# A change to a kernel

A Trainium2 kernel in raw Bass. Each change is traced through the code before it is run; then its result is given, and at the end why.

## The inputs

From the reference program:

~~~python
D_MODEL = 1024
BATCH = 1
SEQ = 1024
DEPTH = 2
GRID_W = 64
CTX_LEN = 256
EPS = 1e-6
POOL_GROUPS = 4
POOL_WINDOWS = (2, 4, 8, 16)
POOL_WIDTH = D_MODEL // 4
POOL_GROUP_DIM = POOL_WIDTH // POOL_GROUPS
HEAD_DIM = 128
N_Q_HEADS = (D_MODEL - POOL_WIDTH) // HEAD_DIM
N_KV_HEADS = 2
ATT_WIDTH = N_Q_HEADS * HEAD_DIM
KV_WIDTH = N_KV_HEADS * HEAD_DIM
Q_BLOCK = 128
ROPE_THETA = 10000.0
ROPE_FREQS = HEAD_DIM // 4
EVEN_SPLITS = (POOL_WIDTH, 2 * POOL_WIDTH, 2 * POOL_WIDTH + ATT_WIDTH,
               2 * POOL_WIDTH + ATT_WIDTH + KV_WIDTH, 2 * POOL_WIDTH + ATT_WIDTH + 2 * KV_WIDTH)
EVEN_IN = 2 * POOL_WIDTH + 2 * ATT_WIDTH + 2 * KV_WIDTH
EVEN_MIX = POOL_WIDTH + ATT_WIDTH
HY_ORDER = 2
HY_WIDTH = 3 * D_MODEL // 4
HY_EMB = 33
HY_BANDS = (HY_EMB - 1) // 2
HY_HIDDEN = 64
HY_DECAY_TARGET = 1e-2
HY_FAST_DECAY = 0.3
HY_SLOW_DECAY = 1.5
FN_WIDTH = D_MODEL - HY_WIDTH
ODD_IN = (HY_ORDER + 2) * HY_WIDTH + 2 * FN_WIDTH
ODD_MIX = HY_WIDTH + FN_WIDTH
def setup_inputs(seed=0):
    out = dict(first_inputs(seed))
    for name, value in second_inputs(seed + 1).items():
        if name != "x":
            out[name + "_2"] = value
    return out
def setup_inputs(seed=0):
    import zlib
    import numpy as np
    out = dict(_drawn_inputs(seed))
    spreads = {}
    factors = {'ctx': 8.0,
     'c_ctx': 5.512,
     'b_mod': 5.807,
     'norm_g': 2.7,
     'pool_scale': 5.599,
     'q_norm_g': 8.0,
     'k_norm_g': 8.0,
     'hy_conv_b': 8.0,
     'hy_b1': 7.104,
     'hy_b2': 5.239,
     'hy_freq': 8.0,
     'ssm_a_re_2': 200.0,
     'ssm_a_im_2': 28.344,
     'ssm_log_dt_2': 30.288,
     'ssm_b_re_2': 39.384,
     'ssm_b_im_2': 39.648,
     'ssm_c_re_2': 39.376,
     'ssm_c_im_2': 39.736}
    for name, (base, spread) in spreads.items():
        noise = np.random.default_rng([zlib.crc32(name.encode()), seed]).standard_normal(out[name].shape)
        drawn = base * np.exp(spread * noise) if base else spread * noise
        out[name] = jnp.asarray(drawn.astype(out[name].dtype))
    for name, factor in factors.items():
        out[name] = (out[name] * factor).astype(out[name].dtype)
    return out
~~~

## The kernel

This version passes the check below. Parts that the changes do not touch are left out, as marked.

~~~python
from contextlib import ExitStack
import numpy as np
import concourse.bass as bass
from concourse import mybir
F32 = mybir.dt.float32
F32R = mybir.dt.float32r
BF16 = mybir.dt.bfloat16
ALU = mybir.AluOpType
ACT = mybir.ActivationFunctionType
AX_X = mybir.AxisListType.X
P = 128
D = 1024
T = 1024
H = 512
KB = D // P
CTX = 256
N_HEADS, N_KV, HD = 6, 2, 128
# ... lines 18 to 24 left out
RMS_EPS, LN_EPS = 1e-6, 1e-5
# ... lines 26 to 63 left out
PLAN = plan()
VECS = {}
for _name, _n in (("cond", 16), ("b_mod", 48), ("norm_g", 16), ("pool_scale", 2), ("q_g", 1), ("k_g", 1),
                  ("conv_w", 54), ("conv_b", 18), ("hy_b1", 1), ("hy_b2", 1), ("hy_freq", 1), ("final_g", 8),
                  ("ln_mix_g", 16), ("ln_mix_b", 16), ("ln_ffn_g", 16), ("ln_ffn_b", 16),
                  ("pick", 2)):
# ... lines 70 to 79 left out
def _build(nc, ctx, ins, out, stop):
    def sb(name, words):
        return ctx.enter_context(nc.sbuf_tensor(name, [P, words], F32))
    def sem(name):
        return ctx.enter_context(nc.semaphore(name))
    with ExitStack() as f32_use:
        XT_ = f32_use.enter_context(nc.sbuf_tensor("resid", [P, KB * T], F32))
# ... lines 87 to 90 left out
        HT_ = first_use.enter_context(nc.sbuf_tensor("hidden", [P, KB * T], F32))
        AR = first_use.enter_context(nc.sbuf_tensor("arena", [P, 29184], F32))
    with ExitStack() as second_use:
        def parts(name, shape):
            return second_use.enter_context(nc.sbuf_tensor(name, [P] + shape, F32R))
# ... lines 96 to 99 left out
    HHI = ctx.enter_context(nc.sbuf_tensor("hidden_high", [P, FB, H], F32R))
# ... lines 101 to 103 left out
    HLO = ctx.enter_context(nc.sbuf_tensor("hidden_low", [P, FB, H], F32R))
    XLO = ctx.enter_context(nc.sbuf_tensor("x_low", [P, KB, H], F32R))
    HIDF = sb("hidden_temps", 3 * H)
    RINV = sb("rinv", T)
    SQ = sb("squares", 2 * H)
    IDENT = sb("ident", P)
    ONES = sb("ones", P)
    VEC = sb("vectors", N_VECS)
    MOD = sb("mods", 96)
    PS = ctx.enter_context(nc.psum_tensor("banks", [P, 8, H], F32))
    def ar(at, words, pattern=None, **kw):
        v = AR[:, at:at + words]
        return v.rearrange(pattern, **kw) if pattern else v
    def three(t, blocks, width):
        return t[:, 0:blocks * width].rearrange("p (k t) -> p k t", k=blocks)
    XT, HT = three(XT_, KB, T), three(HT_, KB, T)
# ... lines 120 to 146 left out
    def wait_tile(eng, st, j, it=None, tiles=0):
        eng.wait_ge(w_full[slot(st, j)], span(16 * loads(st, j), it, 16 * tiles // RING) if it is not None
                    else 16 * loads(st, j))
    def wait_sums(eng, st, j, it=None, tiles=0):
        eng.wait_ge(w_done[slot(st, j)], span(loads(st, j), it, tiles // RING) if it is not None
                    else loads(st, j))
    def wait_pair(eng, st, n, it=None, outs=0):
# ... lines 154 to 160 left out
    def wait_done(eng, done):
        for s, v in done:
            eng.wait_ge(s, v)
# ... lines 164 to 167 left out
    def round_ahead(a, st, j, it=None, tiles=0):
        g = st.t0 + j + 2
        if g - 2 >= G0:
            wait_sums(a, st, j, it, tiles)
        a.wait_ge(w_full[g % RING], span(16 * (g // RING + 1), it, 16 * tiles // RING))
        nc.scalar.activation(WP[:, g % 2, 0, :], WR[:, (g % RING) * TILE:(g % RING + 1) * TILE],
                             ACT.Identity).then_inc(w_hi, 1)
# ... lines 175 to 178 left out
    def split_tile(p, st, j, bank, srcs, at, width, it=None, tiles=0, ks=range(KB), first=True, last=True,
                   block=None):
# ... lines 181 to 203 left out
    S = []
    n_sem = {key: sem("n_" + key) for key in ("sq_ready", "sq_free", "summed", "mean_in", "centred", "spread_in",
                                              "root", "scaled", "shifted")}
    n_count = dict.fromkeys(n_sem, 0)
    def norm_stage(name, src, dst, tokens, eps, gain, shift, after, rinv=None,
                   early=None, seg_in=None, filler=None, parts=False):
# ... lines 210 to 220 left out
        St.done = [(n_sem[key], n_count[key]) for key in ("shifted", "root", "scaled") if uses[key]]
# ... lines 222 to 229 left out
                    mm.then_inc(n_sem["sq_free"], 1)
# ... lines 231 to 236 left out
                                 bias=EPS(eps)).then_inc(n_sem["root"], 1)
# ... lines 238 to 247 left out
                                         ACT.Square).then_inc(n_sem["sq_ready"], 1)
# ... lines 249 to 268 left out
                                                   rinv[:, a:a + w], ALU.mult, ALU.mult).then_inc(n_sem["scaled"], 1)
# ... lines 270 to 274 left out
                                           ALU.mult).then_inc(n_sem["scaled"], 1)
# ... lines 276 to 279 left out
        def reciprocal(v_, link, i):
            a, w = segs[i]
            wait(v_, "root", i + 1)
            link(nc.vector.reciprocal(rinv[:, a:a + w], rinv[:, a:a + w]))
# ... lines 284 to 326 left out
    def EPS(e):
        return EPSV[:, 0:1] if e == RMS_EPS else EPSV[:, 1:2]
# ... lines 329 to 334 left out
    CT = ar(A_Q, KB * CTX, "p (k t) -> p k t", k=KB)
    COS, SIN = ar(A_S0, T), ar(A_S0 + T, T)
    QN, RT = A_S0 + 2 * T, A_S0 + 2 * T + 2 * H
    CTN = ar(A_S0 + 2 * T + 4 * H, KB * CTX, "p (k t) -> p k t", k=KB)
# ... lines 339 to 360 left out
        done = [(mod_done, 2)]
# ... lines 362 to 445 left out
    done = norm_stage("n_ctx", CT, CTN, CTX, RMS_EPS, lambda k: mod(0, 1, k, 1), lambda k: mod(0, 0, k, 1),
                      Setup.done, rinv=ar(A_AG, CTX), early=CTX_EARLY, filler=Setup.between(2))
# ... lines 448 to 468 left out
    SEGS = []
# ... lines 470 to 474 left out
    N_ROT = sum(s[3] for s in SEGS)
# ... lines 476 to 490 left out
        after = ctx_done + [(h_lo, KB), (mod_done, 3)]
        done = pairs_done(PLAN["ev_in"], 20) + [(e_head, N_ROT), (pool_mix, 2), (e_qn, len(SEGS))]
# ... lines 493 to 737 left out
    UNITS = N_HEADS * (T // P)
# ... lines 739 to 743 left out
        after = EvIn.done
        done = [(a_o, UNITS), (pme, 4)]
        def cycles(eng, fn, link=None, per=0):
# ... lines 747 to 910 left out
        done = pairs_done(PLAN["ev_out"], 8) + [(mod_done, 4)]
# ... lines 912 to 959 left out
    done = EvOut.done
    spill = nc.dram_tensor("resid_spill", (D, T), F32, kind="Internal").ap().rearrange("(k p) t -> p k t", p=P)
    spilled, unspilled = sem("spilled"), sem("unspilled")
# ... lines 963 to 1034 left out
        done = [(hp_sin, 2)] + h1_done
# ... lines 1036 to 1082 left out
        done = pairs_done(PLAN["fn_in"], 4) + [(f_out, 2)]
# ... lines 1084 to 1182 left out
    ZS = ar(B_ZS, 2048, **blocks8)
# ... lines 1184 to 1208 left out
    class Hyena(Stage):
        name = "od_in"
        st = PLAN["od_in"]
        done = pairs_done(PLAN["od_in"], 30)
# ... lines 1213 to 1276 left out
        def pe(p):
# ... lines 1278 to 1332 left out
            def inverse(n, mb):
# ... lines 1334 to 1337 left out
                for tb in range(8):
                    for ty in range(2):
                        mm = nc.tensor.matmul(PS[:, 4 + tb // 2, (tb % 2) * 256:(tb % 2 + 1) * 256],
# ... lines 1341 to 1343 left out
                                              skip_group_check=True)
# ... lines 1345 to 1394 left out
        def act(a, link):
            st = Hyena.st
            wait_done(a, Fourier.done)
            def raw(x):
# ... lines 1399 to 1404 left out
                nc.scalar.activation(UC, bank2(pair(st, s)), ACT.Identity, scale=vec("conv_w", 3 * blk + 1),
                                     bias=vec("conv_b", blk))
# ... lines 1407 to 1503 left out
        def dve(v, link):
# ... lines 1505 to 1531 left out
            def scale(n):
# ... lines 1533 to 1565 left out
            def spectrum(n, mb):
                y, k = YF[mb], KSP[mb]
                both(ZS, y)
                zc, zs, kc, ks, lo, hi = ZS[:, 0:4], ZS[:, 4:8], k[:, 0:4], k[:, 4:8], y[:, 0:4], y[:, 4:8]
# ... lines 1570 to 1650 left out
    CK, NC = 8, T // 8
    NG, NP_, QP = 64, 32, 8
    PARITY_BANKS = ((0, 0), (2, 1), (1, 8), (3, 9))
    u_dram = nc.dram_tensor("s5_in", (D, CK, NC), F32, kind="Internal").ap()
    y_dram = nc.dram_tensor("s5_out", (D, CK, NC), F32, kind="Internal").ap()
    cl_dram = nc.dram_tensor("s5_cl", (4, P, QP * 288), F32, kind="Internal").ap()
    e_dram = nc.dram_tensor("s5_e", (4, P, 2 * T), F32, kind="Internal").ap()
# ... lines 1658 to 1662 left out
    s5_r, u_out, u_in, s5_zero, s5_un = (sem("s5_" + x) for x in ("r", "u_out", "u_in", "zero", "un"))
    s5_cl, s5_e, s5_vb, s5_k, s5_km, s5_tp = (sem("s5_" + x) for x in ("cl", "e", "vb", "k", "km", "tp"))
    s5_vt, s5_vbt, s5_v, s5_vr, s5_st, s5_y, s5_ye = (sem("s5_" + x) for x in
                                                     ("vt", "vbt", "v", "vr", "st", "y", "ye"))
    y_out, y_in, s5_hi, s5_part, x_home = (sem("s5_" + x) for x in ("y_out", "y_in", "hi", "part", "x_home"))
    cl_shape = dict(pattern="p (i j n h) -> p i j n h", i=2, j=QP, n=9)
    e_shape = dict(pattern="p (i j c) -> p i j c", i=2, j=QP)
    class S5Prep:
        EPH = [ar(16384 + 2048 * i, 2048, **e_shape) for i in range(2)]
# ... lines 1672 to 1674 left out
        CL = ar(22016, QP * 288, **cl_shape)
        TMP = ar(24320, QP * 144)
        BB = ar(25472, 1024, "p (i j h) -> p i j h", i=2, j=NP_)
# ... lines 1678 to 1730 left out
        def coefficients(v, link):
# ... lines 1732 to 1749 left out
            S5Prep.cmul(link, S5Prep.BB[:, 0], S5Prep.BB[:, 1], CFR.unsqueeze(2).broadcast_to(sh),
                        CFI.unsqueeze(2).broadcast_to(sh), S5Prep.BC[:, 0], S5Prep.BC[:, 1],
# ... lines 1752 to 1775 left out
        def doubled(link, e, js, n, width):
            tt, k = nc.vector.tensor_tensor, 1 << n
            w = [S5Prep.WL[:, i, n, js].unsqueeze(2).broadcast_to([P, width, k]) for i in range(2)]
            t = S5Prep.TMP[:, 0:width * k].rearrange("p (j c) -> p j c", j=width)
            S5Prep.cmul(link, e[:, 0, :, k:2 * k], e[:, 1, :, k:2 * k], e[:, 0, :, 0:k], e[:, 1, :, 0:k], w[0], w[1], t)
        def powers_c(v, link, q):
            tt, CL = nc.vector.tensor_tensor, S5Prep.CL
            j0 = q * QP
            sh = [P, QP, 9, 16]
            pw = [S5Prep.PWR[:, i, :, j0:j0 + QP].rearrange("p n j -> p j n").unsqueeze(3).broadcast_to(sh)
                  for i in range(2)]
            cc = [S5Prep.BC[:, 2 + i, j0:j0 + QP, :].unsqueeze(2).broadcast_to(sh) for i in range(2)]
            if q:
                v.wait_ge(pre_kept, 48 + 16 * q)
            tmp = S5Prep.TMP.rearrange("p (j n h) -> p j n h", j=QP, n=9)
            link(tt(CL[:, 0], pw[0], cc[0], ALU.mult))
            link(tt(tmp, pw[1], cc[1], ALU.mult))
            link(tt(CL[:, 0], CL[:, 0], tmp, ALU.add))
            link(tt(CL[:, 1], pw[0], cc[1], ALU.mult))
            link(tt(tmp, pw[1], cc[0], ALU.mult))
            tt(CL[:, 1], CL[:, 1], tmp, ALU.subtract).then_inc(pre_made, 1)
        def phases(v, link, q):
            js, e = slice(q * QP, (q + 1) * QP), S5Prep.EPH[q % 2]
            if q == 2:
                v.wait_ge(pre_kept_e, 32)
            for i in range(2):
                link(nc.vector.tensor_copy(e[:, i, :, 0:16], S5Prep.PHASE0[:, i, js, :]))
            for n in range(4, 7):
                S5Prep.doubled(link, e, js, n, QP)
            nc.vector.memset(FLAG[:, 0:1], 0.0).then_inc(pre_made, 1)
    VB = [ar(2048 * q, 2048, "p (i j s h) -> p i j s h", i=2, j=QP, s=CK) for q in range(4)]
    EPH = [ar(12800, 2048, **e_shape), ar(0, 2048, **e_shape)]
    MAGC = [SQ[:, :].rearrange("p (j c) -> p j c", j=QP), ar(2048, T, "p (j c) -> p j c", j=QP)]
    PWR = ar(8192, 576, "p (i n j) -> p i n j", i=2, n=9)
    VBT = ar(8192, 2048, "p (j i n) -> p j i n", j=QP, i=2)
# ... lines 1811 to 1824 stand in the diff
        done = pairs_done(PLAN["od_out"], 8)
        base = dict(n_count)
        def waits(eng, key, n):
            eng.wait_ge(n_sem[key], OdOut.base[key] + n)
        def pool(g, link):
            wait_done(g, Hyena.done)
            g.dma_start(PWR, pw_dram.rearrange("p (i n j) -> p i n j", i=2, n=9)).then_inc(s5p_in, 16)
            for i in range(2):
                g.dma_start(BB[i], bb_dram[:, i, :].rearrange("p (j h) -> p j h", j=NP_)).then_inc(s5p_in, 16)
            g.dma_start(M8_, m8_dram).then_inc(s5p_in, 16)
            g.dma_start(DSKIP, ins["s5_skip"]).then_inc(s5p_in, 16)
            for q in range(2):
                g.dma_start(CLS[q], cl_dram[q].rearrange("p (i j n h) -> p i j n h", i=2, j=QP, n=9)).then_inc(s5_cl, 16)
            g.dma_start(EPH[0], e_dram[0].rearrange("p (i j c) -> p i j c", i=2, j=QP)).then_inc(s5_e, 16)
# ... lines 1839 to 1846 stand in the diff
            for n in range(8):
# ... lines 1848 to 1869 stand in the diff
                a.wait_ge(evicted[pair(st, n)], (st.n0 + n) // 2 + 1)
                if n >= 2:
                    OdOut.waits(a, "sq_free", n - 1)
                nc.scalar.activation(SQ[:, :] if n else ACC_SQ, HT[:, n, :], ACT.Square).then_inc(n_sem["sq_ready"], 1)
                if n >= 4 and n % 2 == 0:
                    a.wait_ge(u_out, 16 * (n // 2 - 1))
                nc.scalar.activation(R[n // 2 % 2][:, n % 2, :].rearrange("p (s c) -> p s c", s=CK),
                                     HT[:, n, :].rearrange("p (c s) -> p s c", s=CK), ACT.Identity,
                                     scale=vec("final_g", n)).then_inc(s5_r, 1)
                if n == 6:
                    a.wait_ge(s5_vb, 4)
                    S5.turned_out(a, 0)
# ... lines 1882 to 1891 stand in the diff
            v.wait_ge(unspilled, 48)
            for n in range(8):
# ... lines 1894 to 1900 stand in the diff
                    nc.vector.tensor_tensor(ACC_SQ, ACC_SQ, SQ[:, :], ALU.add).then_inc(n_sem["sq_free"], 1)
# ... lines 1902 to 1908 stand in the diff
        done = [(s5_part, KB)]
        def sp(s):
            E0 = PLAN["od_out"].t0
            def load(e):
                s.wait_ge(w_done[e % RING], e // RING)
                s.dma_start(W[:, e % RING], ins["weights"][e].rearrange("p (k n) -> p k n", k=KB)
                            ).then_inc(w_full[e % RING], 16)
            def inputs_out(q):
                s.wait_ge(s5_r, 2 * (q + 1))
                if q:
                    s.wait_ge(u_out, 16 * q)
# ... lines 1920 to 1928 stand in the diff
                                u_dram[2 * q * P:2 * (q + 1) * P, t, :].rearrange("(g h) c -> h g c", h=16)
# ... lines 1930 to 1993 stand in the diff
            sh = [P, QP, CK, 16]
            pw = [PWR[:, i, 0:CK, j0:j0 + QP].rearrange("p n j -> p j n")[:, :, ::-1].unsqueeze(3)
                  .broadcast_to(sh) for i in range(2)]
            bb = [BB[i][:, j0:j0 + QP, :].unsqueeze(2).broadcast_to(sh) for i in range(2)]
            t4, to = RINV[:, :].rearrange("p (j s h) -> p j s h", j=QP, s=CK), VB[q]
            v.wait_ge(s5p_in, 112)
            link(tt(t4, pw[1], bb[1], ALU.mult))
            link(tt(to[:, 0], pw[0], bb[0], ALU.mult))
            link(tt(to[:, 0], to[:, 0], t4, ALU.subtract))
            link(tt(t4, pw[1], bb[0], ALU.mult))
# ... lines 2004 to 2013 stand in the diff
            link(tt(RV[:, 1], ps[1], er, ALU.mult))
# ... lines 2015 to 2023 stand in the diff
                                                  RV[:, i].rearrange("p j c -> p (j c)"), 0.0,
                                                  ALU.mult, ALU.add))
            link(tt(RV[:, 0], TV[:, 1], ei, ALU.mult))
            link(tt(RV[:, 1], TV[:, 0], ei, ALU.mult))
            if q:
                v.wait_ge(s5_y, 4 * q)
            o = [STT_[:, i, :, 1:NC + 1] for i in range(2)]
            link(tt(o[0], TV[:, 0], er, ALU.mult))
            link(tt(o[1], TV[:, 1], er, ALU.mult))
            link(tt(o[0], o[0], RV[:, 0], ALU.subtract))
            tt(o[1], o[1], RV[:, 1], ALU.add).then_inc(s5_st, 1)
        def dve(v, link):
            tt = nc.vector.tensor_tensor
            def low(k):
                v.wait_ge(s5_hi, k + 1)
                if k == 3:
                    v.wait_ge(s5_y, 16)
                tt(PTA[:, 1, k, :].rearrange("p (c t) -> p c t", t=CK), HT[:, k, :].rearrange("p (t c) -> p c t", t=CK),
# ... lines 2042 to 2071 stand in the diff
            for b in range(4):
                a.wait_ge(s5_vt, 4 * q + b + 1)
                nc.scalar.activation(VBT[:, 2 * b:2 * b + 2], PS[:, 4 + b, :].rearrange("p (j i n) -> p j i n", j=2, i=2),
                                     ACT.Identity).then_inc(s5_vbt, 1)
        def act(a, link):
            def kernels(q):
                if q:
                    a.wait_ge(s5_tp, 16 * CK * q)
                for n, (b, g0) in enumerate(PARITY_BANKS):
                    a.wait_ge(s5_k, 4 * q + n + 1)
                    nc.scalar.activation(KM[0:16, g0:g0 + 7:2, :], PS[0:16, b, :].rearrange("p (g n) -> p g n", g=4),
                                         ACT.Identity).then_inc(s5_km, 1)
            def results(q):
                for n, (b, g0) in enumerate(PARITY_BANKS):
                    a.wait_ge(s5_y, 4 * q + n + 1)
                    nc.scalar.activation(XT_[:, :].rearrange("p (g c) -> p g c", c=NC)[:, 16 * q + g0:16 * q + g0 + 7:2, :],
# ... lines 2088 to 2112 stand in the diff
            p.wait_ge(s5_vb, q + 1)
            for n in range(16):
                j, i = n // 2, n % 2
                mm = nc.tensor.transpose(PS[:, 4 + n // 4, (n % 4) * P:(n % 4 + 1) * P],
# ... lines 2117 to 2143 stand in the diff
                for j in range(QP):
                    for i in range(2):
                        for par in range(2):
                            lo, g = 64 * par, 2 * j + par
                            mm = nc.tensor.matmul(PS[lo:lo + 64, 4 + 2 * i + j // 4, (j % 4) * NC:(j % 4 + 1) * NC],
                                                  VBT[:, j, i, lo:lo + 64],
                                                  XT_[:, (16 * q + g) * NC:(16 * q + g + 1) * NC],
# ... lines 2151 to 2168 stand in the diff
                        for par in range(2):
                            lo = 64 * par
                            mm = nc.tensor.matmul(o(j, par), CL[lo:lo + 64, i, j, 1:CK + 1, :].rearrange("p n h -> p (n h)"),
                                                  STT_[lo:lo + 64, i, j, 0:NC], start=False, stop=(i == 1),
# ... lines 2173 to 2190 stand in the diff
    ZP = PTB[:, :, :, :].rearrange("p a k t -> p (a k t)").rearrange("p (g q k t) -> p g q k t", g=2, q=2, k=KB)
    class Glu(Stage):
        name = "glu"
        st = PLAN["glu"]
        done = [(z_part, KB)]
        def banks(j):
            return pair(PLAN["glu"], j) + 2 * (j // 2 % 2)
        def pe(p):
            st = Glu.st
            with p.Fori(0, st.tiles // 4) as it:
                for j in range(4):
                    p.wait_ge(evicted[pair(st, j)], span((st.n0 + j) // 2 - 1, it, 2))
                    split_tile(p, st, j, 2 * Glu.banks(j), [PTA[:, 0], PTA[:, 1]], 0, T, it, 4,
                               block=(lambda k: p.wait_ge(s5_part, k + 1)) if j == 0 else
                               (lambda k: p.wait_ge(s5_ye, 16)) if j == 2 else None)
        def act(a, link):
            st = Glu.st
            wait_done(a, [(s5_part, 1)])
            for j in range(st.tiles):
                round_ahead(a, st, j)
                if j > 0 and j % 2:
# ... lines 2212 to 2214 left out
                    if b == 1:
                        OdOut.waits(a, "scaled", KB)
                    nc.scalar.activation(SG[b % 2], bank2(Glu.banks(j)),
                                         ACT.Sigmoid).then_inc(evicted[pair(st, j)], 1)
        def dve(v, link):
            st = Glu.st
            for b in range(KB):
# ... lines 2222 to 2225 left out
                hi, lo = (ZP[:, ::-1, q, b, :] for q in range(2))
# ... lines 2227 to 2229 left out
                nc.vector.tensor_tensor(lo, g, hi.bitcast(F32), ALU.subtract).then_inc(z_part, 1)
# ... lines 2231 to 2233 left out
    class HalfNorm:
        USES = {"summed": KB, "mean_in": 1, "centred": KB, "sq_ready": KB, "sq_free": KB - 1, "spread_in": 1,
                "root": 1, "scaled": KB, "shifted": KB}
# ... lines 2237 to 2243 left out
        def wait(self, eng, key, n):
            eng.wait_ge(n_sem[key], self.base[key] + n)
        def x(self, k):
            return XT[:, k, self.cols]
        def pe_mean(self, p):
            self.wait(p, "summed", KB)
            nc.tensor.matmul(self.mean, ONES[:, :], SUM, start=True, stop=True).then_inc(n_sem["mean_in"], 1)
        def pe_spread(self, p):
            self.wait(p, "sq_free", KB - 1)
            nc.tensor.matmul(self.spread, ONES[:, :], SPREAD, start=True, stop=True).then_inc(n_sem["spread_in"], 1)
        def act_square(self, a, ks):
            for k in ks:
                self.wait(a, "centred", k + 1)
                if k >= 3:
                    self.wait(a, "sq_free", k - 2)
                nc.scalar.activation(SQS[(k - 1) % 2] if k else SPREAD, self.x(k),
                                     ACT.Square).then_inc(n_sem["sq_ready"], 1)
        def act_root(self, a):
            self.wait(a, "spread_in", 1)
            nc.scalar.activation(self.spread, self.spread, ACT.Sqrt, scale=1.0 / D,
                                 bias=EPS(LN_EPS)).then_inc(n_sem["root"], 1)
        def act_shift(self, a, ks, high=None):
            for k in ks:
                self.wait(a, "scaled", k + 1)
                if high is not None:
                    nc.scalar.activation(high(k), self.x(k), ACT.Identity, bias=self.shift(k))
                nc.scalar.activation(self.x(k), self.x(k), ACT.Identity,
                                     bias=self.shift(k)).then_inc(n_sem["shifted"], 1)
        def dve_sum(self, v, k):
            if k == 0:
                nc.vector.tensor_copy(self.mean, self.x(0)).then_inc(n_sem["summed"], 1)
                return
            self.wait(v, "summed", k)
            nc.vector.tensor_tensor(SUM if k == KB - 1 else self.mean, self.mean, self.x(k),
                                    ALU.add).then_inc(n_sem["summed"], 1)
        def dve_centre(self, v, ks):
            self.wait(v, "mean_in", 1)
            for k in ks:
                nc.vector.scalar_tensor_tensor(self.x(k), self.mean, -1.0 / D, self.x(k), ALU.mult,
                                               ALU.add).then_inc(n_sem["centred"], 1)
        def dve_add(self, v, ks):
            for k in ks:
                self.wait(v, "sq_ready", k + 1)
                if k > 1:
                    self.wait(v, "sq_free", k - 1)
                nc.vector.tensor_tensor(SPREAD, SPREAD, SQS[(k - 1) % 2], ALU.add).then_inc(n_sem["sq_free"], 1)
# ... lines 2290 to 2295 left out
                                               ALU.mult).then_inc(n_sem["scaled"], 1)
# ... lines 2297 to 2391 left out
    def ffn_half(i, half, norm, summed, behind=None):
# ... lines 2393 to 2401 left out
        class St(Stage):
            name, also, done = down.name, gu.name, pairs_done(down, 8)
# ... lines 2404 to 2469 left out
            def dve(v, link):
                def gate(b, it):
# ... lines 2472 to 2477 left out
                    hi, lo = (t[:, blk, :].rearrange("p a t -> p (a t)") for t in (HHI, HLO))
# ... lines 2479 to 2519 left out
    SBD = 64
# ... lines 2521 to 2555 left out
    class Stick(Stage):
# ... lines 2557 to 2617 left out
        def pe(p):
            Stick.first_pair(p)
            p.wait_ge(sb_mask, 1 + RROW)
            for t in range(BU // 2 + 3):
                pp = 2 * t // NU
                if t < BU // 2:
# ... lines 2624 to 2626 left out
                    for s in (2 * t, 2 * t + 1):
# ... lines 2628 to 2630 left out
                        mm = nc.tensor.matmul(PS[:, 2 + s % 3, 0:w], QS[pp % 2][rows, qb * P:(qb + 1) * P],
                                              KS[pp % 2][rows, c * H:c * H + w], start=True, stop=not leads(s),
                                              skip_group_check=True)
# ... lines 2634 to 2649 left out
                if t >= 3:
# ... lines 2651 to 2657 left out
                    for b in range(w // P):
                        for hd in range(2):
                            mm = nc.tensor.matmul(PS[SBD * hd:SBD * hd + SBD, 7, (qb % 4) * P:(qb % 4 + 1) * P],
# ... lines 2661 to 2663 left out
                                                  skip_group_check=True)
# ... lines 2665 to 2670 left out
        def act(a, link):
# ... lines 2672 to 2692 left out
            for s in range(BU + 9):
                if s < BU:
# ... lines 2695 to 2701 left out
                    nc.scalar.activation(row_at(s), PS[:, 2 + s % 3, 0:w], ACT.Sigmoid,
                                         scale=-SBD ** -0.5).then_inc(sb_s, 1)
# ... lines 2704 to 2811 left out
            mm.then_inc(n_sem["spread_in"], 1)
# ... lines 2813 to 2815 left out
                nc.scalar.activation(LAST_SQ[k], out3.x(k), ACT.Square).then_inc(n_sem["sq_ready"], 1)
# ... lines 2817 to 2875 left out
        link = Link(act, "act")
# ... lines 2877 to 2881 left out
        link = Link(dve, "dve")
# ... lines 2883 to 2887 left out
        link = Link(pool, "pool")
# ... lines 2889 to 2920 left out
    glu = tiles_of(x["ssm_w_glu_2"][0])[:, 0]
# ... lines 2922 to 2976 left out
        lo = (g % 2) * 64
# ... lines 2978 to 3041 left out
~~~

## The check

Each version is built for the chip and then run in the instruction-level simulator with its race detector on. The run must end, and the outputs must be finite and agree with the reference within bounds. A version can fail by a data race, a semaphore race, a deadlock, NaN or inf, wrong values, a read of memory that it has not written, or a refusal by the build. The simulator fills memory that was never written with NaN and refuses most reads of bytes that still belong to an earlier tile. The race detector takes semaphore waits and drains, with what follows from them, as order. Queue order serves between TensorE's matmuls and transposes, except in the row-tile case below; on another engine it does not order a compute instruction's write after an earlier compute instruction's read, whatever the distance. It also counts as data races, when nothing orders them, two engines on one PSUM bank and 32-partition quadrant, reads included; two matmuls from different row tiles of one tiling mode into one bank and quadrant; and two Pool instructions in which different Q7 cores both read or both write the same 16 partitions, the cores being counted from each operand's start partition. A wait on an engine's compute instruction covers its earlier compute instructions. Most reads of SBUF or PSUM bytes last written under another tensor's name are refused, padding included.

## Change 1, to the kernel above

~~~diff
--- before.py
+++ after.py
@@ -1811,14 +1811,17 @@
     KM = ar(10240, 16 * P, "p (g n) -> p g n", g=16)
     DSKIP = AR[32:48, 10240:11264]
     BB = [t.rearrange("p (j h) -> p j h", j=NP_) for t in (W3S[:, :], ar(12288, 512))]
+    HT_ = HT[:, :, :].rearrange("p k t -> p (k t)")
     CLS = [ar(14848 + QP * 288 * i, QP * 288, **cl_shape) for i in range(2)]
+    CLS += [HT_[:, 3840:6144].rearrange(cl_shape["pattern"], i=2, j=QP, n=9), CLS[1]]
     ACC_SQ = ar(19456, T)
     PARTS_OF_ONES = ar(20480, 240)
     M8_, RINV8 = ar(20720, 32), ar(20752, NC)
     RV, TV = ar(20976, 2048, **e_shape), ar(23024, 2048, **e_shape)
     R = [ar(20976 + 2048 * i, 2048, "p (k t) -> p k t", k=2) for i in range(2)]
     STT_ = ar(25072, 2 * QP * (NC + 1), "p (i j c) -> p i j c", i=2, j=QP)
-    TP = ar(27136, 2048, "p (g n) -> p g n", g=16)
+    TP = [t.rearrange("p (g n) -> p g n", g=16) for t in (ar(27136, 2048), HT_[:, 6144:8192])]
+    U0 = ar(25072, 2048, "p (g c) -> p g c", g=16)
     class OdOut(Stage):
         name = "od_out"
         st = PLAN["od_out"]
@@ -1839,8 +1842,11 @@
             nc.gpsimd.memset(PARTS_OF_ONES, 0.0).then_inc(s5_zero, 1)
             g.wait_ge(s5_zero, 1)
             nc.gpsimd.memset(PARTS_OF_ONES[:, 112:128], 1.0).then_inc(s5_zero, 1)
-            nc.gpsimd.memset(TP, 0.0).then_inc(s5_zero, 1)
-            nc.gpsimd.memset(STT_, 0.0).then_inc(s5_zero, 1)
+            nc.gpsimd.memset(TP[0], 0.0).then_inc(s5_zero, 1)
+            g.wait_ge(u_out, 16)
+            for t in range(CK):
+                g.dma_start(U0[16 * t:16 * t + 16], u_dram[0:2 * P, t, :].rearrange("(g h) c -> h g c", h=16)
+                            ).then_inc(s5_e, 16)
         def pe(p):
             wait_done(p, Hyena.done)
             p.wait_ge(unspilled, 48)
@@ -1848,22 +1854,16 @@
                 matmul_tile(p, OdOut.st, n, n, M1)
                 if n == 6:
                     S5.turned(p, 0)
+            wait_done(p, OdOut.done)
+            S5.kernels(p, 0, range(4))
             p.wait_ge(s5_vbt, 4)
             p.wait_ge(s5_zero, 2)
-            for i, sq in enumerate((ACC_SQ, SQ)):
-                if i:
-                    OdOut.waits(p, "sq_ready", 8)
-                else:
-                    OdOut.waits(p, "sq_free", 6)
-                for t in range(CK):
-                    mm = nc.tensor.matmul(PS[:, 4, 0:NC], PARTS_OF_ONES[:, 112 - 16 * t:240 - 16 * t], sq[:, t:T:CK],
-                                          start=(i + t == 0), stop=(i == 1 and t == CK - 1), skip_group_check=True)
-                if i:
-                    mm.then_inc(n_sem["spread_in"], 1)
-                for h in range(2):
-                    mm = nc.tensor.matmul(PS[:, 6 + h, :], ONES[:, :], sq[:, h * H:(h + 1) * H], start=(i == 0),
-                                          stop=(i == 1))
-            mm.then_inc(n_sem["mean_in"], 1)
+            OdOut.waits(p, "sq_free", 7)
+            for t in range(CK):
+                mm = nc.tensor.matmul(PS[:, 4, 0:NC], PARTS_OF_ONES[:, 112 - 16 * t:240 - 16 * t], ACC_SQ[:, t:T:CK],
+                                      start=(t == 0), stop=(t == CK - 1))
+            mm.then_inc(n_sem["spread_in"], 1)
+            S5.kernels(p, 0, range(4, QP))
         def act(a, link):
             st = OdOut.st
             for n in range(8):
@@ -1882,10 +1882,6 @@
             OdOut.waits(a, "spread_in", 1)
             nc.scalar.activation(RINV8, PS[:, 4, 0:NC], ACT.Sqrt, scale=1.0 / D, bias=EPS(RMS_EPS)
                                  ).then_inc(n_sem["root"], 1)
-            OdOut.waits(a, "mean_in", 1)
-            for h in range(2):
-                nc.scalar.activation(RINV[:, h * H:(h + 1) * H], PS[:, 6 + h, :], ACT.Sqrt, scale=1.0 / D,
-                                     bias=EPS(RMS_EPS)).then_inc(n_sem["root"], 1)
         def dve(v, link):
             st = OdOut.st
             wait_done(v, Hyena.done)
@@ -1894,7 +1890,7 @@
                 wait_sums(v, st, n)
                 nc.vector.scalar_tensor_tensor(HT[:, n, :], bank2(pair(st, n)), mod(1, 2, n), HT[:, n, :],
                                                ALU.mult, ALU.add).then_inc(evicted[pair(st, n)], 1)
-                if 1 <= n <= 6:
+                if n:
                     OdOut.waits(v, "sq_ready", n + 1)
                     if n > 1:
                         OdOut.waits(v, "sq_free", n - 1)
@@ -1902,7 +1898,7 @@
                 if n < 4:
                     S5.inputs(v, link, n)
     S.append(OdOut)
-    for _key, _n in (("sq_ready", 8), ("sq_free", 6), ("spread_in", 1), ("mean_in", 1), ("root", 3), ("scaled", KB)):
+    for _key, _n in (("sq_ready", 8), ("sq_free", 7), ("spread_in", 2), ("root", 2), ("scaled", KB)):
         n_count[_key] += _n
     class S5(Stage):
         name = "s5"
@@ -1920,9 +1916,9 @@
                 s.dma_start(u_dram[2 * q * P:2 * (q + 1) * P].rearrange("(k p) s c -> p k (s c)", p=P),
                             R[q % 2]).then_inc(u_out, 16)
             def inputs_in(q):
-                s.wait_ge(u_out, 16 * (q + 1) if q == 3 else 16 * 3)
-                if q:
-                    s.wait_ge(u_in, 16 * CK * q)
+                s.wait_ge(u_out, 16 * (q + 1))
+                if q > 1:
+                    s.wait_ge(u_in, 16 * CK * (q - 1))
                 for t in range(CK):
                     s.dma_start(XT_[16 * t:16 * t + 16, 16 * q * NC:16 * (q + 1) * NC]
                                 .rearrange("p (g c) -> p g c", g=16),
@@ -1930,64 +1926,78 @@
                                 ).then_inc(u_in, 16)
             def toeplitz(q):
                 s.wait_ge(s5_km, 4 * (q + 1))
+                s.wait_ge(s5_zero, 3 if q == 0 else 5)
+                if q > 1:
+                    s.wait_ge(s5_y, 4 * (q - 1))
                 if q:
-                    s.wait_ge(s5_y, 4 * q)
+                    s.wait_ge(s5_tp, 16 * CK * q)
                 for t in range(CK):
-                    s.dma_start(TP[16 * t:16 * t + 16, :, 16 * t:P], KM[0:16, :, 0:P - 16 * t]).then_inc(s5_tp, 16)
+                    s.dma_start(TP[q % 2][16 * t:16 * t + 16, :, 16 * t:P], KM[0:16, :, 0:P - 16 * t]).then_inc(s5_tp, 16)
             for e in range(E0, E0 + 8 + RING):
                 load(e)
                 if e - E0 in (5, 7, 9):
                     inputs_out((e - E0 - 5) // 2)
-            inputs_in(0)
+            inputs_in(1)
             inputs_out(3)
-            for q in range(1, 4):
-                inputs_in(q)
-            s.wait_ge(s5_zero, 4)
             toeplitz(0)
-            s.wait_ge(spilled, 80)
+            inputs_in(2)
+            toeplitz(1)
+            inputs_in(3)
             for q in range(4):
                 s.wait_ge(s5_ye, 4 * (q + 1))
-                for t in range(CK):
-                    s.dma_start(y_dram[256 * q:256 * (q + 1), t, :].rearrange("(g h) c -> h g c", h=16),
-                                XT_[16 * t:16 * t + 16, 16 * q * NC:16 * (q + 1) * NC]
-                                .rearrange("p (g c) -> p g c", g=16)).then_inc(y_out, 16)
-                if q < 3:
-                    toeplitz(q + 1)
-                s.wait_ge(y_out, 16 * CK * (q + 1))
-                if q:
-                    s.wait_ge(y_in, 16 * q)
-                s.dma_start(HT[:, 2 * q:2 * q + 2, :], y_dram[2 * q * P:2 * (q + 1) * P]
-                            .rearrange("(k p) t c -> p k (t c)", p=P)).then_inc(y_in, 16)
+                for t in range(CK if q < 3 else CK // 2):
+                    S5.result_out(s, q, t)
+                if q < 2:
+                    toeplitz(q + 2)
+            s.wait_ge(y_out, 16 * CK * 4)
+            s.dma_start(HT[:, 6:8, :], y_dram[6 * P:8 * P].rearrange("(k p) t c -> p k (t c)", p=P)).then_inc(x_home, 16)
+            s.wait_ge(x_home, 16)
             s.dma_start(XT, spill).then_inc(x_home, 16)
+        def result_out(eng, q, t):
+            eng.dma_start(y_dram[256 * q:256 * (q + 1), t, :].rearrange("(g h) c -> h g c", h=16),
+                          XT_[16 * t:16 * t + 16, 16 * q * NC:16 * (q + 1) * NC]
+                          .rearrange("p (g c) -> p g c", g=16)).then_inc(y_out, 16)
         def pool(g, link):
             def phases_in(q):
-                g.wait_ge(s5_e, 16 * q)
+                g.wait_ge(s5_e, 16 * q + 16 * CK)
                 g.dma_start(EPH[q % 2], e_dram[q].rearrange("p (i j c) -> p i j c", i=2, j=QP)).then_inc(s5_e, 16)
             def powers_in(q):
                 g.wait_ge(s5_cl, 16 * q)
-                g.wait_ge(s5_y, 4 * (q - 1))
-                g.dma_start(CLS[q % 2], cl_dram[q].rearrange("p (i j n h) -> p i j n h", i=2, j=QP, n=9)).then_inc(s5_cl, 16)
+                g.dma_start(CLS[q], cl_dram[q].rearrange("p (i j n h) -> p i j n h", i=2, j=QP, n=9)).then_inc(s5_cl, 16)
             def magnitudes(q):
                 link(nc.gpsimd.tensor_copy(MAGC[q % 2], M8_[:, q * QP:(q + 1) * QP].unsqueeze(2)
                                            .broadcast_to([P, QP, NC])))
                 nc.gpsimd.memset(MAGC[q % 2][:, :, 0:1], 0.0).then_inc(s5_zero, 1)
+            def result_in(q):
+                g.wait_ge(y_out, 16 * CK * (q + 1))
+                if q:
+                    g.wait_ge(y_in, 16 * q)
+                    g.wait_ge(s5_y, 12)
+                g.dma_start(HT[:, 2 * q:2 * q + 2, :], y_dram[2 * q * P:2 * (q + 1) * P]
+                            .rearrange("(k p) t c -> p k (t c)", p=P)).then_inc(y_in, 16)
             g.wait_ge(s5_vt, 4)
             phases_in(1)
             wait_done(g, OdOut.done)
             g.dma_start(spill, HT).then_inc(spilled, 16)
-            OdOut.waits(g, "mean_in", 1)
+            OdOut.waits(g, "sq_free", 7)
             g.wait_ge(s5p_in, 112)
             magnitudes(0)
-            S5.normed(g, nc.gpsimd, 1)
-            S5.normed(g, nc.gpsimd, 2)
+            g.wait_ge(spilled, 80)
+            powers_in(2)
+            nc.gpsimd.memset(TP[1], 0.0).then_inc(s5_zero, 1)
             g.wait_ge(s5_vt, 8)
             magnitudes(1)
-            S5.normed(g, nc.gpsimd, 3)
-            for q in (2, 3):
-                g.wait_ge(s5_st, q - 1)
-                phases_in(q)
-                magnitudes(q)
-                powers_in(q)
+            g.wait_ge(s5_st, 1)
+            phases_in(2)
+            magnitudes(2)
+            result_in(0)
+            g.wait_ge(s5_st, 2)
+            phases_in(3)
+            magnitudes(3)
+            g.wait_ge(s5_y, 8)
+            powers_in(3)
+            result_in(1)
+            result_in(2)
         def inputs(v, link, q):
             tt = nc.vector.tensor_tensor
             j0 = q * QP
@@ -2004,10 +2014,18 @@
             link(tt(to[:, 1], pw[0], bb[1], ALU.mult))
             tt(to[:, 1], to[:, 1], t4, ALU.add).then_inc(s5_vb, 1)
             v.wait_ge(s5_vb, q + 1)
+        def normed(v, q):
+            u = XT_[:, 16 * q * NC:16 * (q + 1) * NC].rearrange("p (g c) -> p g c", g=16)
+            if q:
+                v.wait_ge(u_in, 16 * CK * q)
+            else:
+                v.wait_ge(s5_e, 16 * (CK + 1))
+            nc.vector.tensor_tensor(u, u if q else U0, RINV8.unsqueeze(1).broadcast_to([P, 16, NC]), ALU.mult
+                                    ).then_inc(s5_un, 1)
         def chain(v, link, q):
             tt = nc.vector.tensor_tensor
             v.wait_ge(s5_v, q + 1)
-            v.wait_ge(s5_e, 16 * (q + 1))
+            v.wait_ge(s5_e, 16 * (q + 1) + 16 * CK)
             ps = [PS[:, 4 + 2 * i:6 + 2 * i, :].rearrange("p b (j c) -> p (b j) c", c=NC) for i in range(2)]
             er, ei = EPH[q % 2][:, 0], EPH[q % 2][:, 1]
             link(tt(RV[:, 0], ps[0], er, ALU.mult))
@@ -2015,9 +2033,11 @@
             link(tt(TV[:, 0], ps[1], ei, ALU.mult))
             link(tt(TV[:, 1], ps[0], ei, ALU.mult))
             nc.vector.memset(FLAG[:, 0:1], 0.0).then_inc(s5_vr, 1)
+            if q < 3:
+                S5.normed(v, q + 1)
             link(tt(RV[:, 0], RV[:, 0], TV[:, 0], ALU.add))
             link(tt(RV[:, 1], RV[:, 1], TV[:, 1], ALU.subtract))
-            v.wait_ge(s5_zero, 4 + q + 1)
+            v.wait_ge(s5_zero, (4, 6, 7, 8)[q])
             mg = MAGC[q % 2].rearrange("p j c -> p (j c)")
             for i in range(2):
                 link(nc.vector.tensor_tensor_scan(TV[:, i].rearrange("p j c -> p (j c)"), mg,
@@ -2042,30 +2062,22 @@
                    PTA[:, 0, k, :].bitcast(F32).rearrange("p (c t) -> p c t", t=CK), ALU.subtract).then_inc(s5_part, 1)
             OdOut.waits(v, "root", 1)
             link(nc.vector.reciprocal(RINV8, RINV8))
-            S5.normed(v, nc.vector, 0)
-            v.wait_ge(s5_zero, 4)
+            S5.normed(v, 0)
+            v.wait_ge(s5_un, 1)
+            link(nc.vector.memset(STT_[:, :, :, 0:1], 0.0))
             v.wait_ge(u_out, 64)
-            S5.chain(v, link, 0)
-            S5.chain(v, link, 1)
-            S5.chain(v, link, 2)
-            S5.chain(v, link, 3)
+            for q in range(4):
+                S5.chain(v, link, q)
             v.wait_ge(s5_st, 4)
             for k in range(KB):
                 low(k)
-            OdOut.waits(v, "root", 3)
-            link(nc.vector.reciprocal(RINV[:, :], RINV[:, :]))
-            v.wait_ge(x_home, 16)
+            OdOut.waits(v, "root", 2)
+            v.wait_ge(x_home, 32)
             for k in range(KB):
                 nc.vector.scalar_tensor_tensor(XT[:, k, :], XT[:, k, :], vec("final_g", k), RINV[:, :],
                                                ALU.mult, ALU.mult).then_inc(n_sem["scaled"], 1)
         def bank(q):
             return 4 * (q == 3)
-        def normed(waits, engine, q):
-            waits.wait_ge(u_in, 16 * CK * (q + 1))
-            if q:
-                waits.wait_ge(s5_un, q)
-            u = XT_[:, 16 * q * NC:16 * (q + 1) * NC].rearrange("p (g c) -> p g c", g=16)
-            engine.tensor_tensor(u, u, RINV8.unsqueeze(1).broadcast_to([P, 16, NC]), ALU.mult).then_inc(s5_un, 1)
         def turned_out(a, q):
             if q:
                 a.wait_ge(s5_v, q)
@@ -2088,25 +2100,38 @@
                                          PS[:, S5.bank(q) + b, :].rearrange("p (g c) -> p g c", c=NC),
                                          ACT.Gelu_apprx_tanh).then_inc(s5_ye, 1)
             def high(k):
-                a.wait_ge(y_in, 16 * (k // 2 + 1))
+                if k < 6:
+                    a.wait_ge(y_in, 16 * (k // 2 + 1))
+                else:
+                    a.wait_ge(x_home, 16)
                 nc.scalar.activation(PTA[:, 0, k, :].rearrange("p (c t) -> p c t", t=CK),
                                      HT[:, k, :].rearrange("p (t c) -> p c t", t=CK), ACT.Identity).then_inc(s5_hi, 1)
             kernels(0)
-            for q in range(4):
-                if q < 3:
-                    S5.turned_out(a, q + 1)
-                else:
-                    a.wait_ge(s5_v, 4)
-                    a.wait_ge(s5_tp, 16 * CK * 4)
-                    for j in (-2, -1):
-                        round_ahead(a, PLAN["glu"], j)
-                    a.wait_ge(s5_st, 3)
-                    for k in range(4):
-                        high(k)
+            kernels(1)
+            for q in range(3):
+                S5.turned_out(a, q + 1)
+                if q == 2:
+                    kernels(3)
                 results(q)
-                if q < 3:
-                    kernels(q + 1)
+                if q == 0:
+                    kernels(2)
+            a.wait_ge(s5_st, 3)
+            for k in (0, 1):
+                high(k)
+            a.wait_ge(s5_v, 4)
+            a.wait_ge(s5_tp, 16 * CK * 4)
+            for j in (-2, -1):
+                round_ahead(a, PLAN["glu"], j)
+            for k in (2, 3):
+                high(k)
+            OdOut.waits(a, "spread_in", 2)
+            nc.scalar.activation(RINV[:, :].rearrange("p (c t) -> p t c", t=CK),
+                                 PS[:, 0:2, :].rearrange("p b (t c) -> p (b t) c", c=NC),
+                                 ACT.Identity).then_inc(n_sem["root"], 1)
+            results(3)
             a.wait_ge(s5_ye, 16)
+            for t in range(CK // 2, CK):
+                S5.result_out(a, 3, t)
             for k in range(4, KB):
                 high(k)
         def turned(p, q):
@@ -2117,27 +2142,29 @@
                                          VB[q][:, i, j].rearrange("p s h -> p (s h)"), IDENT[:, :])
                 if n % 4 == 3:
                     mm.then_inc(s5_vt, 1)
+        def kernels(p, q, js):
+            CL = CLS[q]
+            p.wait_ge(s5_cl, 16 * max(q + 1, 2))
+            if q == 1:
+                p.wait_ge(s5_km, 4)
+            elif q:
+                p.wait_ge(s5_ye, 4 * (q - 1))
+            for j in js:
+                for i in range(2):
+                    for par in range(2):
+                        lo = 64 * par
+                        nc.tensor.matmul(PS[0:16, 2 * par + j // 4, (j % 4) * P:(j % 4 + 1) * P],
+                                         BB[i][lo:lo + 64, q * QP + j, :],
+                                         CL[lo:lo + 64, i, j, 0:CK, :].rearrange("p n h -> p (n h)"),
+                                         start=(i == 0), stop=False, skip_group_check=True)
+                for par in range(2):
+                    b = 2 * par + j // 4
+                    mm = nc.tensor.matmul(PS[0:16, b, (j % 4) * P:(j % 4) * P + 16], IDENT[32:48, 32:48],
+                                          DSKIP[:, 256 * q + 64 * b + 16 * (j % 4):256 * q + 64 * b + 16 * (j % 4) + 16],
+                                          start=False, stop=True, skip_group_check=True)
+                    if j % 4 == 3:
+                        mm.then_inc(s5_k, 1)
         def pe(p):
-            def kernels(q):
-                CL = CLS[q % 2]
-                p.wait_ge(s5_cl, 16 * max(q + 1, 2))
-                if q:
-                    p.wait_ge(s5_ye, 4 * q)
-                for j in range(QP):
-                    for i in range(2):
-                        for par in range(2):
-                            lo = 64 * par
-                            nc.tensor.matmul(PS[0:16, 2 * par + j // 4, (j % 4) * P:(j % 4 + 1) * P],
-                                             BB[i][lo:lo + 64, q * QP + j, :],
-                                             CL[lo:lo + 64, i, j, 0:CK, :].rearrange("p n h -> p (n h)"),
-                                             start=(i == 0), stop=False, skip_group_check=True)
-                    for par in range(2):
-                        b = 2 * par + j // 4
-                        mm = nc.tensor.matmul(PS[0:16, b, (j % 4) * P:(j % 4) * P + 16], IDENT[32:48, 32:48],
-                                              DSKIP[:, 256 * q + 64 * b + 16 * (j % 4):256 * q + 64 * b + 16 * (j % 4) + 16],
-                                              start=False, stop=True, skip_group_check=True)
-                        if j % 4 == 3:
-                            mm.then_inc(s5_k, 1)
             def states_in(q):
                 p.wait_ge(s5_vbt, 4 * (q + 1))
                 p.wait_ge(s5_un, q + 1)
@@ -2151,18 +2178,23 @@
                                                   start=True, stop=True)
                 mm.then_inc(s5_v, 1)
             def results(q):
-                CL = CLS[q % 2]
-                p.wait_ge(s5_km, 4 * (q + 1))
+                CL, b0 = CLS[q], S5.bank(q)
                 p.wait_ge(s5_tp, 16 * CK * (q + 1))
-                def o(j, par):
-                    return PS[:, S5.bank(q) + 2 * par + j // 4, (j % 4) * NC:(j % 4 + 1) * NC]
                 if q == 3:
                     p.wait_ge(s5_vr, 4)
+                else:
+                    p.wait_ge(s5_km, (8, 12, 16)[q])
+                if q in (1, 2):
+                    p.wait_ge(s5_ye, 4 * q)
+                def o(j, par):
+                    return PS[:, b0 + 2 * par + j // 4, (j % 4) * NC:(j % 4 + 1) * NC]
                 for j in range(QP):
                     for par in range(2):
                         g = 2 * j + par
-                        nc.tensor.matmul(o(j, par), TP[:, g, :], XT_[:, (16 * q + g) * NC:(16 * q + g + 1) * NC],
+                        nc.tensor.matmul(o(j, par), TP[q % 2][:, g, :], XT_[:, (16 * q + g) * NC:(16 * q + g + 1) * NC],
                                          start=(j % 4 == 0), stop=False, skip_group_check=True)
+                if q == 3:
+                    spread_rows()
                 p.wait_ge(s5_st, q + 1)
                 for j in range(QP):
                     for i in range(2):
@@ -2173,18 +2205,25 @@
                                                   skip_group_check=True)
                             if j % 4 == 3 and i == 1:
                                 mm.then_inc(s5_y, 1)
-            OdOut.waits(p, "root", 3)
+            def spread_rows():
+                p.wait_ge(s5_ye, 12)
+                for t in range(CK):
+                    mm = nc.tensor.matmul(PS[:, t // 4, (t % 4) * NC:(t % 4 + 1) * NC],
+                                          IDENT[:, 16 * t:16 * t + 1].broadcast_to([P, P]), RINV8, start=True, stop=True)
+                mm.then_inc(n_sem["spread_in"], 1)
             states_in(0)
-            wait_done(p, OdOut.done)
-            kernels(0)
+            S5.kernels(p, 1, range(QP))
             for q in range(4):
                 if q < 3:
                     p.wait_ge(s5_vr, q + 1)
                     S5.turned(p, q + 1)
                     states_in(q + 1)
+                if q == 2:
+                    S5.kernels(p, 3, range(QP))
                 results(q)
-                if q < 3:
-                    kernels(q + 1)
+                if q == 0:
+                    S5.kernels(p, 2, range(QP))
+            OdOut.waits(p, "root", 2)
     S.append(S5)
     z_part = sem("z_part")
     SG = [SQ[:, :], RINV[:, :]]
~~~

### Trace

1. The hunks in order.
- Names: `HT_` rebound to a flat HT. `CLS[2]` is HT words 3840:6144, `CLS[3]` is `CLS[1]`, `TP[1]` is HT words 6144:8192, `U0` sits on `STT_`.
- OdOut.pool: zeroes only `TP[0]`, waits u_out 16, loads `U0` with eight DMAs on s5_e.
- OdOut.pe: `kernels(0)` moved in, in two halves; one sum of ACC_SQ into bank 4; the ONES sums and mean_in go.
- OdOut.act: the RINV roots go.
- OdOut.dve: adds for n = 1..7; counts sq_free 7, spread_in 2, root 2.
- sp: inputs 1..3 only, new u_in waits, two TP slots, results out without y_out waits between groups.
- S5.pool: `powers_in(2)` into HT, memset of `TP[1]`, `result_in`.
- DVE: `normed` on Vector only, STT_ column memset, x_home 32.
- ACT: reordered kernels/results, RINV from banks 0-1, half of the last result output.
- PE: `kernels` lifted out, `spread_rows` added.

2. Space. `TP[0]` ends at 27136+2048 = 29184, the arena's end. `U0` spans 25072..27120, inside STT_'s 25072..27136. R[1] is 23024..25072, so U0 misses it. `CLS[1]` is 17152..19456, and ACC_SQ starts at 19456. Nothing overlaps by accident here.

3. Does U0 get overwritten before it is read? `normed(v, 0)` waits s5_e 16*9 = 144: one EPH[0] load plus eight U0 loads, all issued by then. `phases_in(1)` waits 144 before it adds more, so the count is exact. The memset of STT_'s column follows `v.wait_ge(s5_un, 1)`. Closed. Chain waits of 144, 160, 176, 192 match the later phase loads.

4. s5_zero. Increments: 1 and 2 PARTS_OF_ONES, 3 TP[0], 4 magnitudes(0), 5 TP[1], 6, 7, 8 magnitudes(1..3). Chain waits are (4, 6, 7, 8) and toeplitz waits are 3 then 5. These agree.

5. `kernels(0)` now runs before the old root wait. Are BB and DSKIP loaded for PE? `turned(p, 0)` at n == 6 waits s5_vb 1, and DVE reached that after `v.wait_ge(s5p_in, 112)`, which covers PWR, BB, M8_ and DSKIP. CLS[0] is covered by s5_cl 32. Banks 0-3 are freed by `wait_done(p, OdOut.done)`. s5_k increments after j=3 (banks 0, 2) and j=7 (banks 1, 3), the order of PARITY_BANKS. Closed.

6. Who still reads HT when it is reused as scratch? Pool's waits before the first reuse are s5_vt 4, OdOut.done, sq_free 7, s5p_in 112, spilled 80, and s5_cl 32 in `powers_in(2)`.
HT readers are the spill DMA (covered by spilled 80) and, on ACT for each n, `activation(SQ..., HT[:, n, :], ACT.Square).then_inc(sq_ready)` followed by `activation(R[...], HT[:, n, :]..., Identity).then_inc(s5_r, 1)`.
`powers_in(2)` writes words 3840:6144, blocks 3, 4 and 5. The R copy of block 5 precedes Square(6), and sq_free 7 means DVE had seen sq_ready 8, that is Square(7). Copies 3 to 5 are covered.

7. `nc.gpsimd.memset(TP[1], 0.0)` writes words 6144:8192, blocks 6 and 7. The copy of block 6 precedes Square(7) and is covered. The copy of block 7 is issued after Square(7) and signals only s5_r 8. Does anything before the memset carry s5_r 8?
- u_out 16 carries s5_r 2.
- sq_free 7 carries sq_ready 8, which is Square(7) and not the copy behind it.
- The waits s5_vt 4 and s5p_in 112 come from turned(0) and from loads.
- OdOut.done's definition is left out. Its evictions are those DVE writes of HT that ACT itself waits for before Square, so they carry nothing after it.
- spilled 80 ends with Pool's own DMA, which waited for none of ACT's copies.
- s5_r 8 reaches u_out 64 through `inputs_out(3)`, but only DVE and SP wait there. `g.wait_ge(s5_vt, 8)` comes after the memset.
So ACT's read of HT[:, 7, :] and Pool's write of the same words are unordered. In time the spill transfer makes the overlap unlikely, but the detector counts order, not time.

8. The remaining rotation. PE: results(0), kernels(2), results(1), kernels(3), results(2), results(3). kernels(2) needs ye 4 and cl 48; kernels(3) needs ye 8 and cl 64, and `powers_in(3)` waits s5_y 8, so CLS[1] is free. ACT's kernels(2) wants tp 256 and kernels(3) wants tp 384; toeplitz(2) needs km 12 and y 4, which come earlier. toeplitz(3) needs km 16, y 8 and tp 384. results(3) needs tp 512 and vr 4. No cycle appears.

9. `result_in(0)` waits y_out 128. SP issues group 0's eight DMAs (128 in total), toeplitz(2), then group 1's eight after s5_ye 8, with no y_out wait between. Is group 1 held behind Pool's wait? Its chain is ye 8, st 2, s5_zero 6, cl 48, all signalled by Pool before `result_in(0)`, so it is not. Increments of group 1 can meet the 128 while a part of group 0 is in flight. The Trainium skill's DMA page warns of exactly this: two in-flight DMAs sharing a semaphore let a count pass before the first has landed. This is a second fault, on y_out and on the y_dram reads behind it. u_in and s5_tp, by contrast, each wait for the previous group.

10. The end. `result_in(1)` touches words 2048:4096, overlapping CLS[2] from 3840, and waits s5_y 12, after results(2). HT[6:8] is reloaded after y_out 512, hence after all TP[1] reads. x_home 16 is waited on by SP before the second load, so it is unambiguous. `spread_rows` multiplies a broadcast IDENT column 16t with RINV8, giving row 16t on all partitions, in banks 0-1 after ye 12; ACT reads it after spread_in 2. The values are sound.

11. Weighing. The counts, banks and values hold, and no deadlock shows. Two faults remain: the unordered ACT read of HT block 7 against the Pool memset of TP[1], present on every schedule and met early; and the y_out wait that two groups can meet, met later, at the first result load. The forecast is a reported data race on HT words 7168:8192, with the semaphore race as the alternative.

Verdict before the run: it fails with a data race (chance of passing: 7 in 100).

### Result

The version failed with a data race.

~~~text
RaceCondition: Single-core race (core 0)
WRITE(hidden) without proper synchronization with prior op READ(hidden) which is Activation instruction #527, but this WRITE is only synchronized with Activation instructions through #526.
Prior Instruction I-14671 : ACT Activation out=[dt.float32@arena_set+24048:[[29184, 128], [1, 1024]]] in=[dt.float32@hidden_set+7168:[[8192, 128], [1, 8], [8, 128]], 0, dt.float32@vectors_set+166:[[233, 128], [1, 1]], 0] func=ActivationFunctionType.Identity  update:S[s5_r]++1
Current Instruction I-22074 :  PL Memset out=[dt.float32@hidden_set+6144:[[8192, 128], [1, 2048]]] mode=Const constant=0  update:S[s5_zero]++1
~~~

## Trying a fix

Step 7 found it: Activation #527 (I-14671) is the `R` copy of block 7, signalling `s5_r`; Pool's `TP[1]` memset (I-22074) is ordered only through #526, `Square(7)`. Pool must wait for `s5_r` 8. Step 9's shared `y_out` counts get waits on SP and ACT too.

~~~diff
--- before.py
+++ after.py
@@ -1946,4 +1946,6 @@
             for q in range(4):
                 s.wait_ge(s5_ye, 4 * (q + 1))
+                if q:
+                    s.wait_ge(y_out, 16 * CK * q)
                 for t in range(CK if q < 3 else CK // 2):
                     S5.result_out(s, q, t)
@@ -1985,4 +1987,5 @@
             g.wait_ge(spilled, 80)
             powers_in(2)
+            g.wait_ge(s5_r, 8)
             nc.gpsimd.memset(TP[1], 0.0).then_inc(s5_zero, 1)
             g.wait_ge(s5_vt, 8)
@@ -2131,4 +2134,5 @@
             results(3)
             a.wait_ge(s5_ye, 16)
+            a.wait_ge(y_out, 16 * CK * 3)
             for t in range(CK // 2, CK):
                 S5.result_out(a, 3, t)
~~~

`s5_r` 8 is signalled by the block-7 copy itself, which needs nothing from Pool's later work. Each result group now starts after the previous group's 128 increments, on ACT as well for the last half, so waits of 128, 256 and 384 are unambiguous. The new waits close no visible cycle. The remaining risk is a later fault hidden by the early stop, likely in overlays whose addresses are left out, such as `PTA` against the arena. Chance of passing: 74 in 100.

The patched version passed the check.

The run confirms that the patched version meets the check, though it was not run on a chip. The wait for `s5_r` 8 supplies the missing order, so the reported fault is cured and the move of `TP[1]` stays. The `y_out` waits end the overlap of one result group's output with the next group's. No run tested them alone, so the need for them rests on the code. The printed lines show no other place to mend.

## Why change 1 failed

The check's text gives the rule: a wait on an engine's compute instruction covers its earlier compute instructions, and so not the one issued behind it. A write on another engine needs a wait that covers the earlier read itself.

In the passing kernel `TP` lay in the arena, and SP's loads into HT came after `inputs_out(3)`, which waits `s5_r` 8.

On a chip the order is missing too, since engines synchronise only through semaphores. But the memset also waits for a spill DMA of all of HT, so the copy would likely be finished; harm is not run.

The trace in hindsight. Step 7 decided it, with the pair of accesses that the run reported.

Step 7 is false in "`OdOut.done`'s definition is left out": the kernel prints `done = pairs_done(PLAN["od_out"], 8)`, and only the body of `pairs_done` is left out. The message confirms that this wait does not cover the copy of block 7.

Step 7 is also false in "which waited for none of ACT's copies". Before the spill Pool waits for `OdOut.done`, and DVE evicts block 7 only after its add for n = 6, which waits `sq_ready` 7, that is `Square(6)`. So the spill comes after the copies of blocks 0 to 5. It does not wait for the copies of blocks 6 and 7, and the step's conclusion stands.

Step 6 gives two incomplete lists. DVE's `scalar_tensor_tensor` into `HT[:, n, :]` reads HT too, and `sq_free` 7 covers it. Pool also waits `s5_e` 144 in `phases_in(1)`, which adds no cover for ACT's copy of block 7.

Step 9 is false in "all signalled by Pool before `result_in(0)`": `s5_ye` comes from ACT and `s5_st` from DVE; of the four only `s5_zero` and `s5_cl` are Pool's. Its conclusion that group 1 is not held stands.

The second fault, a `y_out` count that two groups can fill, was reported by neither run: the first stopped before it, and the patched version does not have it. There SP waits `16 * CK * q` before each later group, and ACT waits 384 before its half of group 3. Those increments then come after the ones that Pool's waits count, which makes them safe.

To carry over. When scratch is moved onto a buffer that another engine's compute instructions still read, find that engine's last read and check that the new writer's waits, directly or through other engines' waits, reach that instruction, a later compute instruction of its engine or an explicit drain of its engine after the read. A wait that reaches only an earlier instruction does not cover the read.
